# Two-layer sequence model mixing mLSTM, retention and attention with gated feed-forward

A Trainium2 kernel in Tile, and a series of changes to it. Each change is traced through the code, then its result is given.

Each layer projects normalised rows held transposed in `xh` and `xl`, streaming weights through `raw` tiles. Three of the generators given to the `Mixer` (`mlstm`, then `retention`, then `attention`) interleave with the projections, and names in `M.done` decide when each may go on. TensorE runs in program order into two PSUM pools, `psg` with three banks and `psp` with five banks of tag `p`; ScalarE and VectorE empty them into SBUF tiles of tags `S`, `H`, `X` and `stg`. Intermediate results that outlive their slots go through DRAM tiles such as `dr_a`, `dr_v` and `dr_y`. The framework derives semaphore waits from the traced reads and writes of these tiles.

## The inputs

The reference program's inputs, by name, type and shape:

~~~text
x: float32 [1, 512, 1024]
c: float32 [1, 1024]
ctx: float32 [1, 256, 1024]
c_ctx: float32 [1024]
w_mod: float32 [2, 1024, 6144]
b_mod: float32 [2, 6144]
w_in: float32 [2, 1024, 6928]
b_in: float32 [2, 6928]
ret_decay_logit: float32 [2, 2, 4]
ret_gn_g: float32 [2, 512]
attn_qn_g: float32 [2, 64]
attn_kn_g: float32 [2, 64]
mlstm_gn_g: float32 [2, 512]
w_br_ret: float32 [2, 512, 1024]
w_br_att: float32 [2, 512, 1024]
w_br_mlstm: float32 [2, 512, 1024]
w_out: float32 [2, 1024, 1024]
ln1_g: float32 [2, 1024]
ln1_b: float32 [2, 1024]
w_up: float32 [2, 1024, 5632]
conv_w: float32 [2, 3, 5632]
conv_b: float32 [2, 5632]
w_down: float32 [2, 2816, 1024]
ln2_g: float32 [2, 1024]
ln2_b: float32 [2, 1024]
~~~

## The kernel

This version passes the check below. Parts that the changes do not touch are left out, as marked.

~~~python
import contextlib
import functools
import numpy as np
import concourse.bass as bass
import concourse.tile as tile
from concourse import mybir
F32 = mybir.dt.float32
F32R = mybir.dt.float32r
BF = mybir.dt.bfloat16
AF = mybir.ActivationFunctionType
OP = mybir.AluOpType
PSUM = bass.MemoryType.PSUM
DRAM = bass.MemoryType.DRAM
TCKW = dict(schedule_with_timeline_sim=True)
D = 1024
DEPTH = 2
SEQ = 512
CTX = 256
GRID_W = 64
D_FF = 2816
NF = D_FF // 128
EPS = 1e-6
ALPHA = (2.0 * DEPTH) ** 0.25
GROUPS = (5, 5, 6, 6)
GOFF = (0, 5, 10, 16)
O_QR, O_KR, O_VR, O_PR = 0, 256, 512, 1024
O_QA, O_KA, O_VA = 1536, 2048, 2176
O_QM, O_KM, O_VM, O_PM = 2304, 2560, 2816, 3328
O_LI, O_LF, O_G = 3840, 3848, 3856
FM_COLS = ([O_QM, O_QM + 128, O_KM, O_KM + 128] + [O_PM + 128 * i for i in range(4)]
           + [O_QR, O_QR + 128, O_KR, O_KR + 128] + [O_PR + 128 * i for i in range(4)]
           + [O_G + 128 * i for i in range(24)])
B_GL, B_QM, B_KM, B_PM, B_QR, B_KR, B_PR, B_G = 0, 1, 3, 5, 9, 11, 13, 17
TM_COLS = [O_VM, O_VM + 256, O_VR, O_VR + 256, O_QA, O_QA + 256, O_KA]
C_ID, C_DF, C_DB, C_TF, C_TB, C_PF, C_PB = [128 * i for i in range(7)]
C_SEL = 7 * 128
C_MF, C_MB = C_SEL + 512, C_SEL + 640
C_RF = C_MB + 128
C_COS = C_RF + 1024
C_SIN = C_COS + 256
C_POS = C_SIN + 256
C_ND = C_POS + 2
C_SM = C_ND + 4
C_END = C_SM + 8
# ... lines 45 to 83 left out
def layout(inputs):
    f = {k: np.asarray(v) for k, v in inputs.items()}
    A = {}
# ... lines 87 to 130 left out
    return {k: np.ascontiguousarray(v) for k, v in A.items()}
def bc(ap, dim, n):
    shape = list(ap.shape)
    shape.insert(dim, n)
    return ap.unsqueeze(dim).to_broadcast(shape)
class Mixer:
    def __init__(self):
        self.t = 0.0
        self.bg = []
        self.done = set()
    def cost(self, us):
        self.t += us
    def add(self, gen, need=()):
        self.bg.append([gen, set(need), 0.0])
# ... lines 145 to 174 left out
def program(nc, tc, I, OUT):
    from contextlib import ExitStack
    with ExitStack() as es:
        es.enter_context(tc.manual_schedule(engines={mybir.EngineType.PE}))
        _program(es, nc, tc, I, OUT)
def _program(es, nc, tc, I, OUT):
    V, S, G, SP = nc.vector, nc.scalar, nc.gpsimd, nc.sync
    M = Mixer()
    def mm(out, lhsT, rhs, **kw):
        n = 1
        for d in out.shape[1:]:
            n *= d
        r = {F32: 1.7, BF: 0.43}.get(rhs.dtype, 0.425 if n >= 256 else 1.7)
        M.cost(n * r / 1e3)
        nc.tensor.matmul(out, lhsT, rhs, **kw)
    def tr(out, in_):
        M.cost(0.107)
        nc.tensor.transpose(out, in_, ident)
    cst = es.enter_context(tc.tile_pool(name="cst", bufs=1))
    wp = es.enter_context(tc.tile_pool(name="wp", bufs=2))
    xp = es.enter_context(tc.tile_pool(name="xp", bufs=1))
    sp = es.enter_context(tc.tile_pool(name="sp", bufs=1))
    psg = es.enter_context(tc.tile_pool(name="psg", bufs=3, space=PSUM))
    psp = es.enter_context(tc.tile_pool(name="psp", bufs=5, space=PSUM))
    dr = es.enter_context(tc.tile_pool(name="dr", bufs=1, space=DRAM))
    def St(name="s", dt=F32):
        return sp.tile([128, 774], dt, name=name, tag="S", bufs=16)
    def Ht(name="h", dt=F32):
        return sp.tile([128, 512], dt, name=name, tag="H", bufs=12)
    def Xt(name="xres"):
        return sp.tile([128, 6192], F32, name=name, tag="X", bufs=1)
    def stg(name="stg"):
        return wp.tile([128, 768], F32, name=name, tag="stg", bufs=3)
    def small(n, name="sm"):
        return sp.tile([128, 24], F32, name=name, tag="small", bufs=17)[:, :n]
    def pt(name="p"):
        return psp.tile([128, 512], F32, name=name, tag="p")
    def gt(name="g"):
        return psg.tile([128, 512], F32, name=name, tag="g")
    def ctile(shape, name, dt=F32, bufs=1):
        return cst.tile(shape, dt, name=name, tag=name, bufs=bufs)
# ... lines 216 to 231 left out
    bst = ctile([128, 6, 24], "bst")
    V.memset(ones, 1.0)
    G.memset(mhalf, -0.5)
    SP.dma_start(out=bmodT[0], in_=I["bmodT"][0])
    SP.dma_start(out=ident, in_=I["cst"][:, C_ID:C_ID + 128])
    def late_consts():
        SP.dma_start(out=bmodT[1], in_=I["bmodT"][1])
        SP.dma_start(out=selh, in_=I["cst"][:, C_SEL:C_SEL + 512])
        SP.dma_start(out=rf, in_=I["cst"][:, C_RF:C_RF + 1024])
        SP.dma_start(out=nd, in_=I["cst"][:, C_ND:C_ND + 4])
        SP.dma_start(out=pos, in_=I["cst"][:, C_POS:C_POS + 2])
        V.tensor_copy(identb, ident)
        m = Ht("maskf")
        SP.dma_start(out=m[:, :256], in_=I["cst"][:, C_MF:C_MF + 256])
        V.tensor_copy(maskb, m[:, :256])
# ... lines 247 to 251 left out
    V.tensor_scalar(cth, cT.rearrange("p a b -> p (a b)"), 0.5, None, op0=OP.mult)
    V.scalar_tensor_tensor(sc_[:, :, 6:8], ct_t.rearrange("p (a b) -> p a b", b=2), 1.0,
                           cth.rearrange("p (a b) -> p a b", b=2), op0=OP.add, op1=OP.mult)
    dr_x = dr.tile([6, 128, D], F32, name="dr_x")
    dr_g = dr.tile([24, 128, 768], F32, name="dr_g")
    dr_p = [dr.tile([128, 6, 4, 128], F32, name=f"dr_p{i}") for i in range(2)]
    dr_y = [dr.tile([128, 6, 4, 128], F32, name=f"dr_y{i}") for i in range(3)]
    dr_q = [dr.tile([128, 768], F32, name=f"dr_q{i}") for i in range(4)]
    dr_v = [dr.tile([128, 6, 128], F32, name=f"dr_v{i}") for i in range(4)]
    dr_a = dr.tile([6, 128, 768], F32, name="dr_a")
    def wload(src, n=1024):
        raw = wp.tile([128, 1024], F32, name="raw", tag="raw", bufs=5)
        with tc.high_priority():
            M.wdma = SP.dma_start(out=raw[:, :n], in_=src)
        return raw
    def wblock(src, n=1024):
        raw = wload(src, n)
        h = wp.tile([128, 1024], F32R, name="wh", tag="wh", bufs=2)
        l = wp.tile([128, 1024], F32R, name="wl", tag="wl", bufs=2)
        with tc.high_priority():
            S.copy(h[:, :n], raw[:, :n])
            V.tensor_tensor(l[:, :n], raw[:, :n], h[:, :n].bitcast(F32), op=OP.subtract)
        return h, l
    mod_tail = []
    def flush_mod():
        if not mod_tail:
            return
        part = mod_tail[0][1]
        pm = pt("pm")
        for i in range(2):
            mm(pm[:, 8 * i:8 * i + 8], part[:, 128 * i:128 * i + 128], selm, start=True, stop=True)
        p4 = pm[:, :16].rearrange("p (k u s) -> p k u s", k=2, s=2)
        for u, ((l, idx, q), _) in enumerate(mod_tail):
            V.scalar_tensor_tensor(modc[l][:, idx, 2 * q:2 * q + 2], p4[:, :, u], 1.0 if idx in (1, 4) else 0.0,
                                   bc(bmodT[l][:, 8 * idx + 2 * q:8 * idx + 2 * q + 2], 2, 2), op0=OP.add, op1=OP.add)
        mod_tail.clear()
    def mod_unit(l, idx, q):
        u = len(mod_tail) % 4
        pp = pt("pp")
        for half in range(2):
            raw = wload(I["wmod"][l, idx * 4 + q, half]).rearrange("p (k n) -> p k n", k=4)
            for k in range(4):
                mm(pp[32 * k:32 * k + 32, :256], sc_[:, 4 * half + k, 6 - 2 * u:38 - 2 * u], raw[:, k, :],
                   start=(half == 0), stop=(half == 1))
        M.cost(-2.4)
        if len(mod_tail) == 4:
            flush_mod()
        if u == 0:
            part = wp.tile([128, 256], F32, name="part", tag="part", bufs=2)
            S.copy(part, pp[:, :256])
        else:
            part = mod_tail[0][1]
            V.tensor_tensor(part, pp[:, :256], part, op=OP.add)
        mod_tail.append(((l, idx, q), part))
    modq = [(0, i, q) for i in (2, 3, 4, 5) for q in range(4)] + [(1, i, q) for i in range(6) for q in range(4)]
    def tmod(l, idx, n=1):
        for _ in range(n):
            if modq and modq[0][:2] <= (l, idx):
                mod_unit(*modq.pop(0))
    def need_mod(l, idx):
        while modq and modq[0][:2] <= (l, idx):
            mod_unit(*modq.pop(0))
        if any(e[0][:2] <= (l, idx) for e in mod_tail):
            flush_mod()
    def gate_rows(rows, l, idx, nstream, key):
        need_mod(l, idx)
        pend = []
        for s in range(nstream):
            r = []
            rows.append(r)
            for hf in range(2):
                dg = Ht("dg")
                with tc.issue_after(M.xl.ins):
                    V.tensor_tensor(dg.rearrange("p (k f) -> p k f", k=4), bc(ident, 1, 4),
                                    bc(modc[l][:, idx, 4 * hf:4 * hf + 4, s], 2, 128), op=OP.mult)
                pend.append((r, dg))
        yield 4
        for r, dg in pend:
            p = pt("pgr")
            mm(p, ones, dg, start=True, stop=True)
            t = Ht("grow")
            S.copy(t, p)
            r.append(t)
            yield 1
        M.done.add(key)
    def bc_rows(src):
        r = []
        for hf in range(2):
            t = Ht("lnrow")
            SP.dma_start(out=t, in_=src[512 * hf:512 * hf + 512].unsqueeze(0).to_broadcast([128, 512]))
            r.append(t)
        return r
    def rstd_of(var, n, scale=1.0):
        t = small(n, "veps")
        V.tensor_scalar(t, var, scale, EPS, op0=OP.mult, op1=OP.add)
        r = small(n, "rstd")
        G.tensor_tensor(r, t, mhalf[:, :n], op=OP.pow)
        return r
    def stats(pieces):
        st = small(6 * len(pieces), "bst")
        for i, a in enumerate(pieces):
            V.bn_stats(st[:, 6 * i:6 * i + 6], a)
        mv = small(2, "mv")
        V.bn_aggr(mv, st)
        return mv, rstd_of(mv[:, 1:2], 1)
    def to_xT(xn, t, xh, xl, mc, sidx, s, hfs=(0, 1)):
        cols = slice(128 * t, 128 * t + 128)
        for hf in hfs:
            p = pt("ptr")
            for k in range(4):
                tr(p[:, 128 * k:128 * k + 128], xn[hf][:, 128 * k:128 * k + 128])
            m = Ht("mod")
            for k in range(4):
                kk = 4 * hf + k
# ... lines 366 to 375 left out
    def new_xT():
        return (xp.tile([128, 8, 768], F32R, name="xh", tag="xh"), xp.tile([128, 8, 768], F32R, name="xl", tag="xl"))
    def fm(blk, xh, xl, segs, evac, nk=8, kb=0, co=0, w=128):
        h, l = blk
        n = nk * 3
# ... lines 381 to 391 left out
    def tm(srcs, lhs, tiles, nks, evac, hook=None, w=256):
# ... lines 393 to 397 left out
        for src, nk in zip(srcs, nks):
# ... lines 399 to 412 left out
            done += nk
    def x_lhs(xh, xl):
        return lambda k, t, lo: (xl if lo else xh)[:, k, 128 * t:128 * t + 128]
    def evac_bias(out, g, bcol, scale=1.0):
        S.activation(out, g, AF.Identity, bias=bcol, scale=scale)
# ... lines 418 to 438 left out
    def states(C, km, vt, dv, kdf, ca):
        for j in range(2):
            C.append([St(f"C{j}{u}")[:, :6 * dv].rearrange("p (s i e) -> p s i e", s=3, i=2) for u in range(2)])
        of, ob = (4, 5, 0, 1, 2, 3), (5, 4, 3, 2, 1, 0)
        nxt = [{of[i]: of[i + 1] for i in range(5)}, {ob[i]: ob[i + 1] for i in range(5)}]
        for j in range(2):
            V.memset(C[j][1][0:64, 1], 0.0)
            V.memset(C[j][1][64:128, 2], 0.0)
        got = [set(), set()]
        done = [1, 1]
        order = (of, ob)
        seq = (4, 5, 3, 0, 2, 1)
        kds = {}
        def first(c):
            p = pt("pkt")
            for j in range(2):
                tr(p[:, 128 * j:128 * j + 128], km[j][:, 128 * c:128 * c + 128])
            kd = Ht("kd").rearrange("p (h d e) -> p h d e", h=4, d=2)
            for d in range(2):
                V.tensor_tensor(kd[:, :, d, :], p[:, :256].rearrange("p (h e) -> p h e", h=4), bc(kdf(c, d), 2, 64),
                                op=OP.mult)
            kds[c] = kd
        def second(c):
            kd = kds.pop(c)
            for j in range(2):
                u = pt("pU")[:, :2 * dv].rearrange("p (i e) -> p i e", i=2)
                for i in range(2):
                    h = 2 * j + i
                    mm(u[:, i, :], kd[:, h].rearrange("p d e -> p (d e)"), vt[h][:, c * dv:c * dv + dv], start=True, stop=True)
                for d in range(2):
                    if c in nxt[d]:
                        n = nxt[d][c]
                        sl = slice(64 * d, 64 * d + 64)
                        S.copy(C[j][n // 3][sl, n % 3], u[sl])
            for d in range(2):
                got[d].add(c)
                while done[d] < 6 and order[d][done[d] - 1] in got[d]:
                    a, n = order[d][done[d] - 1], order[d][done[d]]
                    sl = slice(64 * d, 64 * d + 64)
                    for h in range(4):
                        j, i = divmod(h, 2)
                        V.scalar_tensor_tensor(C[j][n // 3][sl, n % 3, i, :], C[j][a // 3][sl, a % 3, i, :],
                                               ca(h, a)[sl], C[j][n // 3][sl, n % 3, i, :], op0=OP.mult, op1=OP.add)
                    done[d] += 1
        first(seq[0])
        yield 1.2
        for i in range(6):
            if i < 5:
                first(seq[i + 1])
            second(seq[i])
            yield 3
    def scores(km, qm, c):
        ps = [pt("pSe"), pt("pSo")]
        for h in range(4):
# ... lines 493 to 496 left out
    def mlstm_rows(gl, bfm):
        li, xx, aa, bb, ea, mm_ = St("li"), St("xx"), St("aa"), St("bb"), St("ea"), St("mm")
        for g, a, b in gl:
            evac_bias(li[0:36, a:b], g[0:36], bfm[0:36, B_GL:B_GL + 1])
            evac_bias(xx[0:36, a:b], g[64:100], bfm[64:100, B_GL:B_GL + 1])
        return li, xx, aa, bb, ea, mm_
    def mlstm(l, tiles, qm, km, vm, chunks, nq):
# ... lines 504 to 515 left out
        for c in range(6):
            cs = slice(128 * c, 128 * c + 128)
            V.tensor_tensor_scan(bb[0:4, cs], ones[0:4], xx[0:4, cs], 0.0, op0=OP.mult, op1=OP.add)
            V.tensor_tensor_scan(bb[32:36, cs][:, ::-1], ones[32:36], xx[32:36, cs][:, ::-1], 0.0,
                                 op0=OP.mult, op1=OP.add)
        V.tensor_tensor(ea[r, n], li[r, n], bb[r, n], op=OP.subtract)
# ... lines 522 to 524 left out
        for i in range(6):
            for d, c in ((0, (4, 5, 0, 1, 2, 3)[i]), (1, 5 - i)):
                rr = slice(32 * d, 32 * d + 4)
                a = ea[rr, 128 * c:128 * c + 128]
                m = mx[rr, 128 * c:128 * c + 128]
# ... lines 530 to 533 left out
                col = 128 * c + e
                V.tensor_copy(me[rr, c:c + 1], mx[rr, col:col + 1])
                if i < 5:
                    cn = (4, 5, 0, 1, 2, 3)[i + 1] if d == 0 else 4 - i
                    V.tensor_tensor(mp[rr, cn:cn + 1], bb[rr, col:col + 1], mx[rr, col:col + 1], op=OP.add)
        ai, x2, sc = li, aa, xx
        v6 = lambda t: t.rearrange("p (c t) -> p c t", c=6)
        V.tensor_tensor(v6(ai[r, n]), bc(mp[r], 2, 128), v6(mx[r, n]), op=OP.subtract)
        S.activation(ai[r, n], ai[r, n], AF.Exp)
        G.memset(x2[:, n], 0.0)
        V.tensor_tensor(x2[r, n], bb[r, n], mx[r, n], op=OP.add)
        S.activation(x2[r, n], x2[r, n], AF.Exp, scale=-1.0)
        V.tensor_tensor(v6(x2[64:100, n]), v6(ea[r, n]), bc(me[r], 2, 128), op=OP.subtract)
        S.activation(x2[64:100, n], x2[64:100, n], AF.Exp)
        car = small(6, "car")
        V.tensor_tensor(car[r], mp[r], me[r], op=OP.subtract)
        S.activation(car[r], car[r], AF.Exp)
        yield 27
        for c0, nn in ((0, 4), (4, 2)):
            p = pt("psc")
            for c in range(nn):
                tr(p[:, 128 * c:128 * c + 128], x2[:, 128 * (c0 + c):128 * (c0 + c) + 128])
            S.copy(sc[:, 128 * c0:128 * (c0 + nn)], p[:, :128 * nn])
        p = pt("pca")
        for h in range(4):
            mm(p[:, 6 * h:6 * h + 6], selh[0:36, h, :], car[0:36, :], start=True, stop=True)
        ca = ctile([128, 24], "ca")
        V.tensor_copy(ca, p[:, :24])
        yield "vm"
        sc3 = sc[:, :768].rearrange("p (c r) -> p c r", c=6)
        C = []
        yield from states(C, km, vm, 129, lambda c, d: sc3[:, c, 64 + 32 * d:68 + 32 * d],
                          lambda h, c: ca[:, 6 * h + c:6 * h + c + 1])
        qd = []
        for h in range(4):
            j, r0 = h // 2, 64 * (h % 2)
            q = St("qd")
            for n0, n1 in ((0, 512), (512, nq)):
                if n1 <= n0:
                    continue
                p = pt("pai")
                mm(p[:, :n1 - n0], selh[0:36, h, :], ai[0:36, n0:n1], start=True, stop=True)
                for d in range(2):
                    V.tensor_tensor(q[64 * d:64 * d + 64, n0:n1], qm[j][r0:r0 + 64, n0:n1],
                                    p[64 * d:64 * d + 64, :n1 - n0], op=OP.mult)
            qd.append(q)
            yield 2.2
        yield "pm"
        def expo(c):
            for d in range(2):
                V.tensor_tensor(rf[64 + 32 * d:68 + 32 * d, d].rearrange("p (h t) -> p h t", h=4),
                                bc(mx[32 * d:32 * d + 4, 128 * c:128 * c + 128], 1, 4), bc(nd[32 * d:32 * d + 4], 2, 128),
                                op=OP.mult)
        def stage_a(c):
            cs = slice(128 * c, 128 * c + 128)
            ps = scores(km, qm, c)
            Pd = []
            for d in range(2):
                pe = pt("pE")
                mm(pe, ea[0:100, cs], rf[0:100, d, :], start=True, stop=False)
                mm(pe.rearrange("p (h t) -> p h t", h=4), identb, bc(maskb[:, d], 1, 4), start=False, stop=True)
                w = Ht("w")
                S.activation(w, pe, AF.Exp)
                w4 = w.rearrange("p (j i t) -> p j i t", j=2, i=2)
                for i in range(2):
                    V.tensor_tensor(w4[:, :, i, :], ps[i][:, :256].rearrange("p (j t) -> p j t", j=2), w4[:, :, i, :],
                                    op=OP.mult)
                Pd.append(w)
            return Pd
        def stage_b(c, Pd):
            cs = slice(128 * c, 128 * c + 128)
            hs = Ht("hs")
            for j in range(2):
                pn = [pt("pNf")[:, :258].rearrange("p (i e) -> p i e", i=2), pt("pNb")[:, :258].rearrange("p (i e) -> p i e", i=2)]
                for d in range(2):
                    for i in range(2):
                        h = 2 * j + i
                        mm(pn[d][:, i, :], Pd[d][:, 128 * h:128 * h + 128], vm[h][:, 129 * c:129 * c + 129],
                           start=(i == 0), stop=False, skip_group_check=True)
                for i in range(2):
                    h = 2 * j + i
                    for d in range(2):
                        mm(pn[d][:, i, :], qd[h][64 * d:64 * d + 64, cs], C[j][c // 3][64 * d:64 * d + 64, c % 3, i, :],
                           start=False, stop=True, skip_group_check=True)
                M.cost(-0.45)
                dn, rc = small(4, "dn"), small(4, "rc")
                for d in range(2):
                    S.activation(dn[:, 2 * d:2 * d + 2], pn[d][:, :, 128], AF.Abs)
                V.tensor_tensor(dn.rearrange("p (d i) -> p d i", d=2), dn.rearrange("p (d i) -> p d i", d=2),
                                sc3[:, c, 0:64].rearrange("p (d r) -> p d r", d=2)[:, :, 2 * j:2 * j + 2], op=OP.max)
                V.reciprocal(rc, dn)
                for i in range(2):
                    h = 2 * j + i
                    ho = hs[:, 128 * h:128 * h + 128]
                    S.activation(ho, pn[0][:, i, 0:128], AF.Identity, scale=rc[:, i:i + 1])
                    V.scalar_tensor_tensor(ho, pn[1][:, i, 0:128], rc[:, 2 + i:3 + i], ho, op0=OP.mult, op1=OP.add)
            return head_norm(hs.rearrange("p (h e) -> p h e", h=4))
        expo(chunks[0])
        yield 1.5
        Pd = stage_a(chunks[0])
        prev = None
        for i, c in enumerate(chunks):
# ... lines 636 to 638 left out
            if prev:
                readout(prev[0], 0, prev[1])
            yn = stage_b(c, Pd)
            yield 1.5
            if i + 1 < len(chunks):
                Pd = stage_a(chunks[i + 1])
            prev = (yn, c)
        yield 4.5
# ... lines 647 to 676 left out
    def retention(l, chunks, nq):
        qt, mask, kt, cd = ret_tables(l)
        qr, kr, vr = [], [], []
        for i in range(2):
            t = St("kr")
            SP.dma_start(out=t[:, :768], in_=dr_q[2 + i])
            kr.append(t)
        for i in range(4):
            t = St("vr")
            SP.dma_start(out=t[:, :768], in_=dr_v[i].rearrange("p c e -> p (c e)"))
            vr.append(t)
        for i in range(2):
            t = St("qr")
            SP.dma_start(out=t[:, :nq], in_=dr_q[i][:, :nq])
            qr.append(t)
        yield 11
        C = []
        yield from states(C, kr, vr, 128, lambda c, d: kt[:, d], lambda h, c: cd[:, h:h + 1])
        qd = []
        nch = nq // 128
        for h in range(4):
            j, r0 = h // 2, 64 * (h % 2)
            q = St("qdr")
            for d in range(2):
                V.tensor_tensor(q[64 * d:64 * d + 64, :nq].rearrange("p (c t) -> p c t", c=nch),
                                qr[j][r0:r0 + 64, :nq].rearrange("p (c t) -> p c t", c=nch),
                                bc(qt[r0:r0 + 64, d, j], 1, nch), op=OP.mult)
            qd.append(q)
        def stage_a(c):
            ps = scores(kr, qr, c)
            P_ = Ht("Pr")
            P4 = P_.rearrange("p (j i t) -> p j i t", j=2, i=2)
            m4 = mask.rearrange("p (j i) t -> p j i t", i=2)
            for i in range(2):
                V.tensor_tensor(P4[:, :, i, :], ps[i][:, :256].rearrange("p (j t) -> p j t", j=2), m4[:, :, i, :],
                                op=OP.mult)
            return P_
        def stage_b(c, P_):
            cs = slice(128 * c, 128 * c + 128)
            po = pt("pO")
            for h in range(4):
                j, i = divmod(h, 2)
                mm(po[:, 128 * h:128 * h + 128], P_[:, 128 * h:128 * h + 128], vr[h][:, 128 * c:128 * c + 128],
                   start=True, stop=False)
                mm(po[:, 128 * h:128 * h + 128], qd[h][:, cs], C[j][c // 3][:, c % 3, i, :], start=False, stop=True)
            return head_norm(po.rearrange("p (h e) -> p h e", h=4))
        yield 6
        P_ = stage_a(chunks[0])
        prev = None
        for i, c in enumerate(chunks):
            yield 2.0
            Pn = stage_a(chunks[i + 1]) if i + 1 < len(chunks) else None
            if prev:
                readout(prev[0], 1, prev[1])
            prev = (stage_b(c, P_), c)
            P_ = Pn
        yield 4.5
        readout(prev[0], 1, prev[1])
        M.done.add(f"r{l}")
# ... lines 736 to 752 left out
    def attention(l, qtiles, ydir):
        g, Cg, Sg = rope_tables(l)
        Vt = St("va")
        KH = [St("KH", F32R) for _ in range(2)]
        KL = [St("KL", F32R) for _ in range(2)]
# ... lines 758 to 787 left out
        def whole(gen):
            try:
                while True:
                    next(gen)
            except StopIteration as e:
                return e.value
# ... lines 794 to 814 left out
        def prep(t):
            return normed(t, 0, 8, 0)
        def stack(qn):
# ... lines 818 to 820 left out
            Q = [Ht("Qe", F32R), Ht("Qo", F32R)]
# ... lines 822 to 827 left out
        def score(Q, t, u):
# ... lines 829 to 834 left out
            for si, (a, b) in enumerate(segs):
# ... lines 836 to 838 left out
                V.tensor_reduce(mx[:, si:si + 1], pr[:, :b - a], axis=mybir.AxisListType.X, op=OP.max)
                prs.append(pr)
            ns = len(segs)
            if ns == 2:
# ... lines 843 to 856 left out
            return pe, segs
        def flip(pe, segs):
            PT = St("PT")
            for a, b in segs:
                pq = pt("pPT")
                for kk in range((b - a) // 128):
                    tr(pq[:, 128 * kk:128 * kk + 128], pe[:, a + 128 * kk:a + 128 * kk + 128])
                S.copy(PT[:, a:b], pq[:, :b - a])
            return PT
        def av(po, PTs, gi, k0):
            for j in (2 * gi, 2 * gi + 1):
                for kt in range(k0, 6):
                    for i in range(2):
                        mm(po[64 * i:64 * i + 64, 128 * j:128 * j + 128],
                           Vt[:, 128 * kt + 64 * gi:128 * kt + 64 * gi + 64],
                           PTs[2 * (j - 2 * gi) + i][:, 128 * kt:128 * kt + 128], start=(kt == k0), stop=(kt == 5))
                M.cost(-0.2 * (6 - k0))
        units = [(t, u) for t in qtiles for u in range(8)]
        qn = whole(prep(qtiles[0]))
        yield 7.5
        Q = {qtiles[0]: stack(qn)}
        yield 1.5
        pend = {}
        pts = {}
        po = None
        for n in range(len(units) + 3):
            if n < len(units):
                t, u = units[n]
                pend[n] = score(Q[t], t, u)
                if t != qtiles[-1]:
                    if u == 0:
                        tn = qtiles[qtiles.index(t) + 1]
                        qg = prep(tn)
                    if u < 6:
                        try:
                            next(qg)
                        except StopIteration as e:
                            qn = qn if e.value is None else e.value
            if 2 <= n <= len(units) + 1:
                pts[n - 2] = flip(*pend.pop(n - 2))
            if n >= 3:
                t, u = units[n - 3]
                if u % 4 == 3:
                    if u == 3:
                        po = pt("pAV")
                    av(po, [pts.pop(n - 6 + i) for i in range(4)], u // 4, 0 if t < 4 else 4)
                    if u == 7:
                        if ydir:
                            ydir[0](t, po)
                        else:
                            y = Ht("ya")
                            S.copy(y, po)
                            SP.dma_start(out=dr_y[2][:, t].rearrange("p f t -> p (f t)"), in_=y)
                        M.done.add(f"a{l}.{t}")
            if n < len(units) and units[n][1] == 7 and units[n][0] != qtiles[-1]:
# ... lines 912 to 917 left out
    def brow(l, i):
        t = wp.tile([128, 256], F32, name="brow", tag="brow", bufs=1)
        SP.dma_start(out=t, in_=I["btm"][l, i].unsqueeze(0).to_broadcast([128, 256]))
        return t
    def xsrc(l, t):
        if l == 0:
            return I["x"][128 * t:128 * t + 128] if t < 4 else I["ctx"][128 * (t - 4):128 * (t - 4) + 128]
        return dr_x[t]
    def start_x(xh, xl):
        order = (4, 5, 0, 1, 2, 3)
        xts = {}
        def load(t):
            xt = xts[t] = [Ht("xt"), Ht("xt")]
            src = xsrc(0, t)
            for hf in range(2):
                SP.dma_start(out=xt[hf], in_=src[:, 512 * hf:512 * hf + 512])
# ... lines 934 to 945 left out
        for hf in range(2):
            if hf:
                yield "mods"
            for t in order:
# ... lines 950 to 954 left out
                yield 0 if hf else 0.5
    def finish(key, X, xslot, gname, bname, l, tiles, emit, xT=None, mc=None, sidx=0, mi=None):
        lg, lb = bc_rows(I[gname][l]), bc_rows(I[bname][l])
        prev = None
        def post(t, xn):
            need_mod(*mi[:2])
            tmod(*mi[2:])
            to_xT(xn, t, xT[0], xT[1], mc, sidx, int(t >= 4))
            M.done.add(f"{key}.{t}")
# ... lines 964 to 993 left out
        if prev:
            post(*prev)
        M.done.add(f"{key}.end")
    def accumulate(l, X, xslot, ts, g, q, rows, first, final):
        hf, co = divmod(q, 2)
        i = 0
        while i < len(ts):
# ... lines 1001 to 1003 left out
            t = ts[i]
            tmp = stg()
            t3 = tmp[:, :256 * n].rearrange("p (t c) -> p t c", c=256)
            V.tensor_tensor(t3, g[:, i:i + n], bc(rows[int(t >= 4)][hf][:, 256 * co:256 * co + 256], 1, n), op=OP.mult)
            xs = X[:, xslot(t):xslot(t) + n, 256 * q:256 * q + 256]
            V.scalar_tensor_tensor(xs, xs, ALPHA if first else 1.0, t3, op0=OP.mult, op1=OP.add)
            if final:
                for u in range(t, t + n):
                    V.bn_stats(bst[:, u, 6 * q:6 * q + 6], X[:, xslot(u), 256 * q:256 * q + 256])
            i += n
    LAT, ALL = ((0, 512),), ((0, 512), (512, 768))
    def layer(l, xT, key):
        last = l == DEPTH - 1
        nq = 512 if last else 768
        qseg = LAT if last else ALL
        nqt = nq // 128
        chunks = tuple(range(nqt))
        xh, xl = xT
        bfm = ctile([128, 41], "bfm", bufs=2)
        SP.dma_start(out=bfm, in_=I["bfm"][l])
# ... lines 1024 to 1032 left out
        SP.dma_start(out=conv.rearrange("p a b -> p (a b)"), in_=I["convT"][l])
        def tm_in(i, evac, tiles, hook=None):
            b = brow(l, i)
            yield from tm([I["wtm"][l, i, 0], I["wtm"][l, i, 1]], x_lhs(xh, xl), tiles, (4, 4), lambda ts, g: evac(ts, g, b), hook)
        xin = Xt("xin")
        vm = [xin[:, 774 * h:774 * h + 774] for h in range(4)]
        km_ = [xin[:, 3096 + 768 * i:3864 + 768 * i] for i in range(2)]
        qm_ = [xin[:, 4632 + 768 * i:5400 + 768 * i] for i in range(2)]
        for h in range(4):
            G.memset(vm[h].rearrange("p (c e) -> p c e", c=6)[:, :, 128:129], 1.0)
        def ev_vm(i):
            def ev(ts, g, b):
                for hh in range(2):
                    V.tensor_tensor(vm[2 * i + hh].rearrange("p (c e) -> p c e", c=6)[:, ts[0]:ts[0] + len(ts), 0:128],
                                    g[:, :, 128 * hh:128 * hh + 128], bc(b[:, 128 * hh:128 * hh + 128], 1, len(ts)), op=OP.add)
            return ev
        glt = St("glt")
        G.memset(glt[:, :768], 0.0)
        def tm_vmg(tiles):
            b = brow(l, 1)
            put = ev_vm(1)
            def ev(ts, g):
                put(ts, g[:, :, 0:256], b)
                V.tensor_copy(glt[:, 128 * ts[0]:128 * ts[0] + 128].rearrange("p (a e) -> p a e", a=4)[:, :, 0:4],
                              g[:, 0, 256:272].rearrange("p (a e) -> p a e", a=4))
            cuts = (0, 816, 1632, 2176)
            yield from tm([I["wvg"][l][:, a:b] for a, b in zip(cuts, cuts[1:])], x_lhs(xh, xl), tiles, (3, 3, 2), ev, w=272)
        def ev_vr(i):
            def ev(ts, g, b):
                t = stg()
                n = len(ts)
                t3 = t[:, :256 * n].rearrange("p (t c) -> p t c", c=256)
                V.tensor_tensor(t3, g, bc(b, 1, n), op=OP.add)
                for hh in range(2):
                    SP.dma_start(out=dr_v[2 * i + hh][:, ts[0]:ts[0] + n], in_=t3[:, :, 128 * hh:128 * hh + 128])
            return ev
        def ev_a(i):
            def ev(ts, g, b):
                t = stg()
                n = len(ts)
                t3 = t[:, :256 * n].rearrange("p (t c) -> p t c", c=256)
                V.tensor_tensor(t3, g, bc(b, 1, n), op=OP.add)
                c0 = (0, 256, 512)[i]
                for ti in range(n):
                    SP.dma_start(out=dr_a[ts[ti]][:, c0:c0 + 256], in_=t3[:, ti])
            return ev
        def first_tiles(hf, ts):
            if not hf and ts[0] == 4:
                mod_unit(0, 1, 2)
            for t in ts:
                yield f"{key}.{t}.{hf}"
            if not hf and ts[0] == 4:
                mod_unit(0, 0, 2)
            if not hf and ts[0] == 2:
                mod_unit(0, 0, 3)
                flush_mod()
                with tc.issue_after(M.wdma.ins):
                    late_consts()
                M.done.add("mods")
            if not hf and ts[0] == 0:
                mod_unit(0, 1, 3)
        if l == 0:
            yield from tm_in(0, ev_vm(0), (4, 5, 0, 1, 2, 3), first_tiles)
            for ts in ((4, 5, 0), (1, 2, 3)):
                yield from tm_vmg(ts)
        else:
            for t in (4, 5):
                yield f"{key}.{t}"
            for i in range(2):
                yield from tm_in(2 + i, ev_vr(i), (4, 5))
            for t in (0, 1):
                yield f"{key}.{t}"
            for i in range(2):
                yield from tm_in(2 + i, ev_vr(i), (0, 1))
            for t in (2, 3):
                yield f"{key}.{t}"
            yield from tm_in(0, ev_vm(0), (4, 5, 0, 1, 2, 3))
            for ts in ((4, 5, 0), (1, 2, 3)):
                yield from tm_vmg(ts)
        qm, km = [], []
        for i in range(2):
            t = km_[i]
            km.append(t)
            if i:
                gl = []
                for a, b in ALL:
                    p = pt("pgl")
                    for c in range(a, b, 128):
                        tr(p[:, c - a:c - a + 128], glt[:, c:c + 128])
                    gl.append((p[:, :b - a], a, b))
                M.add(mlstm(l, mlstm_rows(gl, bfm), qm, km, vm, chunks, nq))
            yield from fm(wblock(I["wfm"][l, B_KM - 1 + i]), xh, xl, ALL,
                          lambda g, a, b: evac_bias(t[:, a:b], g, bq[:, B_KM + i:B_KM + i + 1], scale=0.125))
        for i in range(2):
            t = qm_[i]
            qm.append(t)
            yield from fm(wblock(I["wfm"][l, B_QM - 1 + i]), xh, xl, qseg,
                          lambda g, a, b: evac_bias(t[:, a:b], g, bfm[:, B_QM + i:B_QM + i + 1]))
        M.done.add("vm")
        def p_gate(br, f):
            col = (B_PM if br == 0 else B_PR) + f
            def ev(g, a, b):
                t = stg()
                n = b - a
                S.activation(t[:, :n], g, AF.Tanh, scale=0.5, bias=bh[:, col:col + 1])
                if br == 0:
                    V.tensor_scalar(t[:, :n], t[:, :n], 1.0, gnh[:, f:f + 1], op0=OP.add, op1=OP.mult)
                else:
                    u = stg()
                    V.tensor_scalar(u[:, :n], g, bfm[:, col:col + 1], gnh[:, 4 + f:5 + f], op0=OP.add, op1=OP.mult)
                    V.scalar_tensor_tensor(t[:, :n], t[:, :n], 1.0, u[:, :n], op0=OP.add, op1=OP.mult)
                SP.dma_start(out=dr_p[br][:, a // 128:b // 128, f, :], in_=t[:, :n].rearrange("p (c t) -> p c t", t=128))
            yield from fm(wblock(I["wfm"][l, col - 1]), xh, xl, qseg, ev)
        for f in range(4):
            yield from p_gate(0, f)
            tmod(0, 4)
        M.done.add("pm")
        for i in range(2):
            def ev(g, a, b):
                t = stg()
                evac_bias(t[:, :b - a], g, bq[:, B_KR + i:B_KR + i + 1], scale=0.125)
                SP.dma_start(out=dr_q[2 + i][:, a:b], in_=t[:, :b - a])
            yield from fm(wblock(I["wfm"][l, B_KR - 1 + i]), xh, xl, ALL, ev)
            tmod(0, 4)
        for i in range(2):
            def ev(g, a, b):
                t = stg()
                evac_bias(t[:, :b - a], g, bfm[:, B_QR + i:B_QR + i + 1])
                SP.dma_start(out=dr_q[i][:, a:b], in_=t[:, :b - a])
            yield from fm(wblock(I["wfm"][l, B_QR - 1 + i]), xh, xl, qseg, ev)
            tmod(0, 4)
        for i in range(2):
            yield from tm_in(2 + i, ev_vr(i), (2, 3) if l else (0, 1, 2, 3, 4, 5))
        for f in range(4):
            yield from p_gate(1, f)
        M.add(retention(l, chunks, nq), [f"m{l}"])
        yield from tm_in(6, ev_a(2), (0, 1, 2, 3, 4, 5))
        for i in (0, 1):
            yield from tm_in(4 + i, ev_a(i), tuple(range(nqt)))
        M.done.add("qa")
        ydir = []
        M.add(attention(l, chunks, ydir), [f"r{l}"])
        for f in range(24):
            def ev(g, a, b):
                t = stg()
                S.activation(t[:, :b - a], g, AF.Tanh, scale=0.5, bias=bh[:, B_G + f:B_G + f + 1])
                SP.dma_start(out=dr_g[f][:, a:b], in_=t[:, :b - a])
            yield from fm(wblock(I["wfm"][l, B_G - 1 + f]), xh, xl, qseg, ev)
        yh, yl = new_xT()
        def yprep(bi):
            for k in range(4):
                t = stg()
                kk = 4 * (bi % 2) + k
                SP.dma_start(out=t[:, :nq].rearrange("p (c t) -> p c t", t=128), in_=dr_y[bi][:, :nqt, k, :])
                S.copy(yh[:, kk, :nq], t[:, :nq])
                V.tensor_tensor(yl[:, kk, :nq], t[:, :nq], yh[:, kk, :nq].bitcast(F32), op=OP.subtract)
        def yatt(t, y):
            c = slice(128 * t, 128 * t + 128)
            y3 = y.rearrange("p (f t) -> p f t", f=4)
            S.copy(yh[:, 0:4, c], y3)
            V.tensor_tensor(yl[:, 0:4, c], y3, yh[:, 0:4, c].bitcast(F32), op=OP.subtract)
        def yatt_load(t):
            y = stg()[:, :512]
            SP.dma_start(out=y, in_=dr_y[2][:, t].rearrange("p f t -> p (f t)"))
            yatt(t, y)
        zt = None
        zh, zl = [None] * 8, [None] * 8
        def zv(f, a, b):
            if not last:
                return zt[:, 768 * f + a:768 * f + b]
            if b - a == 256:
# ... lines 1204 to 1206 left out
        def split(x):
            return x.rearrange("p (s c) -> p s c", c=256) if last and x.shape[1] == 512 else x
# ... lines 1209 to 1226 left out
                    def ev(g, a, b):
                        z = zv(f, a, b)
                        if bi == 0:
                            V.scalar_tensor_tensor(z, split(gs[:, a:b]), 1.0, split(g), op0=OP.add, op1=OP.mult)
                        else:
                            V.scalar_tensor_tensor(gs[:, a:b], gs[:, a:b], 1.0, g, op0=OP.add, op1=OP.mult)
                            V.tensor_tensor(z, z, split(gs[:, a:b]), op=OP.add)
# ... lines 1234 to 1249 left out
        X = None
# ... lines 1251 to 1261 left out
        for pi, ats in enumerate(aparts):
# ... lines 1263 to 1266 left out
            if pi == 0:
                X = (zt if last else Xt())[:, :6144].rearrange("p (t c) -> p t c", t=6)
# ... lines 1269 to 1329 left out
                    def emit(t, hf):
                        c = slice(512 * hf, 512 * hf + 512)
                        SP.dma_start(out=OUT[128 * t:128 * t + 128, c], in_=X[:, xslot(t), c])
                    M.add(finish(key2, X, xslot, "ln2_g", "ln2_b", l, lt, emit))
                else:
                    def emit(t, hf):
                        if hf:
                            SP.dma_start(out=dr_x[t], in_=X[:, xslot(t)])
# ... lines 1338 to 1381 left out
def kernel(**inputs):
    import concourse.bacc as _bacc
    from concourse.bass_utils import run_bass_kernel_spmd as _run
    A = layout(inputs)
    nc = _bacc.Bacc("TRN2", target_bir_lowering=False, num_devices=1)
    I = {k: nc.dram_tensor(f"in_{k}_dram", a.shape, mybir.dt.from_np(a.dtype), kind="ExternalInput").ap() for k, a in A.items()}
    out = nc.dram_tensor("out_0_dram", (1, SEQ, D), F32, kind="ExternalOutput").ap()
# ... lines 1389 to 1393 left out
~~~

## The check

Each version is built for the chip and then run in the instruction-level simulator with its race detector on. The run must end, and the outputs must be finite and agree with the reference within bounds. A version can fail by a data race (a PSUM bank conflict among them), a semaphore race, a deadlock, NaN or inf, wrong values, a read of memory that it has not written, or a refusal by the build. The simulator fills memory that was never written with NaN and refuses most reads of bytes that still belong to an earlier tile. Tile gives a tile its slot at its first write; tiles of one tag take their slots in the order in which the code first writes them, while other ready work may be reordered; a deadlock over slots is found when the kernel is built.

## Change 1, to the kernel above

~~~diff
--- before.py
+++ after.py
@@ -605,11 +605,6 @@
             hs = Ht("hs")
             for j in range(2):
                 pn = [pt("pNf")[:, :258].rearrange("p (i e) -> p i e", i=2), pt("pNb")[:, :258].rearrange("p (i e) -> p i e", i=2)]
-                for d in range(2):
-                    for i in range(2):
-                        h = 2 * j + i
-                        mm(pn[d][:, i, :], Pd[d][:, 128 * h:128 * h + 128], vm[h][:, 129 * c:129 * c + 129],
-                           start=(i == 0), stop=False, skip_group_check=True)
                 for i in range(2):
                     h = 2 * j + i
                     for d in range(2):
~~~

The change removes from `stage_b` the matmuls of `Pd` with `vm` into `pn`, leaving the `qd` by `C` matmuls with their flags as they were. Two things are to be checked: whether the columns of `pn` that the `start=False` matmuls write have a defined starting state, and whether `hs` and `dn` still receive every term that the reference sums.

`pt` gives every tile tag `p`, and `psp` has `bufs=5`, so each `pn` tile takes a bank that an earlier tile such as `pE`, `pSe` or `pm` has used. After the diff the only matmuls into `pn[d][:, i, :]` are those of `qd` with `C`, under `start=False, stop=True`. The Trainium skill, page "PSUM — Partial Sum Buffer", states that such a matmul adds where the written bit is set and overwrites where it is clear. Earlier tiles leave bits set: the last matmul of `flush_mod` sets columns 8 to 15 of the bank of `pm`, and `pn[d][:, 0, :]` spans columns 0 to 128. No `start=True` into `pn` clears them. The accumulation into `pNf` therefore reads bytes that still belong to an earlier tile, and the simulator refuses it.

`dn` reads column 128 of each half of `pn`, and `hs` reads columns 0 to 127. Both now lack the `Pd` by `vm` sum inside the chunk. That second fault gives wrong numbers, also on a chip, but it shows only when outputs are compared, after the refused read.

Verdict: it reads memory that it has not written, or goes out of bounds.

Result: the version read memory that it had not written, or went out of bounds.

~~~text
RuntimeError: Attempt to read data for psum tensor pNf_1867 (id: 92) accessed memory that's potentially conflicting with
  - pm_1804 (line 211, 
~~~

## Change 2, to the kernel above

~~~diff
--- before.py
+++ after.py
@@ -605,17 +605,13 @@
             hs = Ht("hs")
             for j in range(2):
                 pn = [pt("pNf")[:, :258].rearrange("p (i e) -> p i e", i=2), pt("pNb")[:, :258].rearrange("p (i e) -> p i e", i=2)]
-                for d in range(2):
-                    for i in range(2):
-                        h = 2 * j + i
-                        mm(pn[d][:, i, :], Pd[d][:, 128 * h:128 * h + 128], vm[h][:, 129 * c:129 * c + 129],
-                           start=(i == 0), stop=False, skip_group_check=True)
                 for i in range(2):
                     h = 2 * j + i
                     for d in range(2):
+                        mm(pn[d][:, i, :], Pd[d][:, 128 * h:128 * h + 128], vm[h][:, 129 * c:129 * c + 129],
+                           start=True, stop=False)
                         mm(pn[d][:, i, :], qd[h][64 * d:64 * d + 64, cs], C[j][c // 3][64 * d:64 * d + 64, c % 3, i, :],
-                           start=False, stop=True, skip_group_check=True)
-                M.cost(-0.45)
+                           start=False, stop=True)
                 dn, rc = small(4, "dn"), small(4, "rc")
                 for d in range(2):
                     S.activation(dn[:, 2 * d:2 * d + 2], pn[d][:, :, 128], AF.Abs)
@@ -863,14 +859,14 @@
                     tr(pq[:, 128 * kk:128 * kk + 128], pe[:, a + 128 * kk:a + 128 * kk + 128])
                 S.copy(PT[:, a:b], pq[:, :b - a])
             return PT
-        def av(po, PTs, gi, k0):
-            for j in (2 * gi, 2 * gi + 1):
-                for kt in range(k0, 6):
-                    for i in range(2):
-                        mm(po[64 * i:64 * i + 64, 128 * j:128 * j + 128],
-                           Vt[:, 128 * kt + 64 * gi:128 * kt + 64 * gi + 64],
-                           PTs[2 * (j - 2 * gi) + i][:, 128 * kt:128 * kt + 128], start=(kt == k0), stop=(kt == 5))
-                M.cost(-0.2 * (6 - k0))
+        def av(po, PTs, j, k0):
+            for kt in range(k0, 6):
+                for i in range(2):
+                    gi = (2 * j + i) // 4
+                    mm(po[64 * i:64 * i + 64, 128 * j:128 * j + 128],
+                       Vt[:, 128 * kt + 64 * gi:128 * kt + 64 * gi + 64], PTs[i][:, 128 * kt:128 * kt + 128],
+                       start=(kt == k0), stop=(kt == 5))
+            M.cost(-0.1 * (6 - k0))
         units = [(t, u) for t in qtiles for u in range(8)]
         qn = whole(prep(qtiles[0]))
         yield 7.5
@@ -896,10 +892,10 @@
                 pts[n - 2] = flip(*pend.pop(n - 2))
             if n >= 3:
                 t, u = units[n - 3]
-                if u % 4 == 3:
-                    if u == 3:
+                if u % 2 == 1:
+                    if u == 1:
                         po = pt("pAV")
-                    av(po, [pts.pop(n - 6 + i) for i in range(4)], u // 4, 0 if t < 4 else 4)
+                    av(po, (pts.pop(n - 4), pts.pop(n - 3)), u // 2, 0 if t < 4 else 4)
                     if u == 7:
                         if ydir:
                             ydir[0](t, po)
~~~

The change runs each `stage_b` accumulation group in `pn` to its end before the next, and calls `av` once per pair of units instead of per four. Two things are to be checked: whether each `start=True` in a bank of `pn` leaves the other group's sum correct, and whether `po`, held from `u == 1` to `u == 7`, leaves enough slots of tag `p`.

In the bank of `pNf` the order is now: `Pd` by `vm` into columns 0 to 128 with `start=True`, `qd` by `C` onto them, then the same pair on columns 129 to 257. The Trainium skill, page "PSUM — Partial Sum Buffer", states that a start clears the bank's written bits and not its data. When the start for `i == 1` clears them, the group for `i == 0` has had both its matmuls, so its sum stays. `pNb` is another bank.

For odd `u`, `pts.pop(n - 4)` and `pts.pop(n - 3)` are units `u - 1` and `u`, which are `2*j` and `2*j + 1` for `j = u // 2`. The four calls fill four blocks of 128 columns, and each chain ends at `kt == 5` before the next block starts. The two chains of a block write partitions 0 to 63 and 64 to 127, which are different quadrants, so neither start clears the other's bits. `po` takes one of five slots. `score` keeps one `pr` for each of at most two segments, and `flip` holds one `pPT` until `S.copy`. That is at most four slots in the printed lines, and none of these releases waits for `po` to be emptied.

Verdict: it passes the check.

Result: the version passed the check.

## Change 3, on top of change 2

~~~diff
--- before.py
+++ after.py
@@ -1007,6 +1007,11 @@
                 for u in range(t, t + n):
                     V.bn_stats(bst[:, u, 6 * q:6 * q + 6], X[:, xslot(u), 256 * q:256 * q + 256])
             i += n
+    def accumulate_wide(X, xslot, t, g, hf, rows, first):
+        tmp = stg()[:, :512]
+        V.tensor_tensor(tmp, g, rows[int(t >= 4)][hf], op=OP.mult)
+        xs = X[:, xslot(t), 512 * hf:512 * hf + 512]
+        V.scalar_tensor_tensor(xs, xs, ALPHA if first else 1.0, tmp, op0=OP.mult, op1=OP.add)
     LAT, ALL = ((0, 512),), ((0, 512), (512, 768))
     def layer(l, xT, key):
         last = l == DEPTH - 1
@@ -1092,14 +1097,12 @@
             for ts in ((4, 5, 0), (1, 2, 3)):
                 yield from tm_vmg(ts)
         else:
-            for t in (4, 5):
-                yield f"{key}.{t}"
-            for i in range(2):
-                yield from tm_in(2 + i, ev_vr(i), (4, 5))
-            for t in (0, 1):
-                yield f"{key}.{t}"
-            for i in range(2):
-                yield from tm_in(2 + i, ev_vr(i), (0, 1))
+            for ts in ((4, 5), (0, 1)):
+                for t in ts:
+                    yield f"{key}.{t}"
+                for i in range(2):
+                    yield from tm_in(2 + i, ev_vr(i), ts)
+                yield from tm_in(6, ev_a(2), ts)
             for t in (2, 3):
                 yield f"{key}.{t}"
             yield from tm_in(0, ev_vm(0), (4, 5, 0, 1, 2, 3))
~~~

The change defines `accumulate_wide` and, in the second layer, adds early `tm_in(6, ev_a(2), ts)` passes over four tiles, keeping the later pass over all six. Two things are to be checked: whether the early writes to `dr_a` stay ordered after the first layer's reads and agree with the later ones, and whether `xh` and `xl` hold those tiles when the passes run.

The first layer's `attention` takes tiles 0 to 5 in order, and the scores of tile 5 follow its `prep`, so all of its reads of `dr_a` are traced before its output for tile 5. That output enters the layer's rows through `yatt` or `yatt_load`. The first early pass stands behind `yield f"{key}.{t}"` for tiles 4 and 5, and `post` adds that name after `to_xT` has written the finished tile. The early writes are thus traced after those reads, and since `dr_a` is a pool tile the framework adds the waits. Early and late passes use the same `I["wtm"][l, 6, ...]`, the same `brow(l, 6)` and the same columns 512 to 767. The late one rewrites all six tiles before `M.add(attention(l, chunks, ydir), [f"r{l}"])`.

`x_lhs` reads columns `128 * t` to `128 * t + 127`, so each pass touches only the two tiles whose names it awaited. `xh` and `xl` have one slot each, and the next `new_xT()` comes after the loop over 24 blocks. Nothing calls `accumulate_wide`, so it emits no instruction.

Verdict: it passes the check.

Result: the version passed the check.

## Change 4, to the kernel above

~~~diff
--- before.py
+++ after.py
@@ -258,6 +258,8 @@
     dr_y = [dr.tile([128, 6, 4, 128], F32, name=f"dr_y{i}") for i in range(3)]
     dr_q = [dr.tile([128, 768], F32, name=f"dr_q{i}") for i in range(4)]
     dr_v = [dr.tile([128, 6, 128], F32, name=f"dr_v{i}") for i in range(4)]
+    dr_m = {(l, i, s): dr.tile([D], F32, name=f"dr_m{l}{i}{s}") for l in range(DEPTH) for i in range(2) for s in range(2)}
+    dr_ai = [dr.tile([36, 768], F32, name=f"dr_ai{l}") for l in range(DEPTH)]
     dr_a = dr.tile([6, 128, 768], F32, name="dr_a")
     def wload(src, n=1024):
         raw = wp.tile([128, 1024], F32, name="raw", tag="raw", bufs=5)
@@ -315,25 +317,11 @@
             flush_mod()
     def gate_rows(rows, l, idx, nstream, key):
         need_mod(l, idx)
-        pend = []
         for s in range(nstream):
-            r = []
-            rows.append(r)
-            for hf in range(2):
-                dg = Ht("dg")
-                with tc.issue_after(M.xl.ins):
-                    V.tensor_tensor(dg.rearrange("p (k f) -> p k f", k=4), bc(ident, 1, 4),
-                                    bc(modc[l][:, idx, 4 * hf:4 * hf + 4, s], 2, 128), op=OP.mult)
-                pend.append((r, dg))
-        yield 4
-        for r, dg in pend:
-            p = pt("pgr")
-            mm(p, ones, dg, start=True, stop=True)
-            t = Ht("grow")
-            S.copy(t, p)
-            r.append(t)
-            yield 1
+            SP.dma_start(out=dr_m[l, int(idx == 5), s].rearrange("(k p) -> p k", p=128), in_=modc[l][:, idx, :, s])
+            rows.append(bc_rows(dr_m[l, int(idx == 5), s]))
         M.done.add(key)
+        yield 0
     def bc_rows(src):
         r = []
         for hf in range(2):
@@ -561,22 +549,24 @@
         V.tensor_copy(ca, p[:, :24])
         yield "vm"
         sc3 = sc[:, :768].rearrange("p (c r) -> p c r", c=6)
+        aib = []
+        for j in range(2):
+            for d in range(2):
+                t = St("aib")
+                for i in range(2):
+                    SP.dma_start(out=t[64 * i:64 * i + 64, :nq],
+                                 in_=dr_ai[l][32 * d + 2 * j + i, :nq].unsqueeze(0).to_broadcast([64, nq]))
+                aib.append(t)
         C = []
         yield from states(C, km, vm, 129, lambda c, d: sc3[:, c, 64 + 32 * d:68 + 32 * d],
                           lambda h, c: ca[:, 6 * h + c:6 * h + c + 1])
-        qd = []
-        for h in range(4):
-            j, r0 = h // 2, 64 * (h % 2)
-            q = St("qd")
-            for n0, n1 in ((0, 512), (512, nq)):
-                if n1 <= n0:
-                    continue
-                p = pt("pai")
-                mm(p[:, :n1 - n0], selh[0:36, h, :], ai[0:36, n0:n1], start=True, stop=True)
-                for d in range(2):
-                    V.tensor_tensor(q[64 * d:64 * d + 64, n0:n1], qm[j][r0:r0 + 64, n0:n1],
-                                    p[64 * d:64 * d + 64, :n1 - n0], op=OP.mult)
-            qd.append(q)
+        qd = [St("qd") for _ in range(4)]
+        for j in range(2):
+            for d in range(2):
+                t = aib.pop(0)
+                for i in range(2):
+                    s = slice(64 * i, 64 * i + 64)
+                    V.tensor_tensor(qd[2 * j + i][64 * d:64 * d + 64, :nq], qm[j][s, :nq], t[s, :nq], op=OP.mult)
             yield 2.2
         yield "pm"
         def expo(c):
~~~

The change builds the gate rows through `dr_m` and forms `qd` from `aib` tiles loaded by broadcast from `dr_ai`, replacing matmul broadcasts in both places. Two things are to be checked: whether the `dr_m` round trip keeps the column order of the `grow` tiles, and whether every row of `dr_ai[l]` that the `aib` loads read holds that layer's exponentiated `ai`.

The old path computed `ones` by `dg`, where `dg` is `ident` times `modc`, so column `128*k + f` of half `hf` held `modc[l][f, idx, 4*hf + k, s]`. The new store goes through `rearrange("(k p) -> p k", p=128)`, which puts `modc[l][p, idx, k, s]` at element `128*k + p`. `bc_rows` then cuts elements `512 * hf` to `512 * hf + 511`. The order is the same, and the framework makes each load wait for the store to its `dr_m` tile.

`dr_ai` is a name that this diff introduces, as DRAM tiles of 36 by 768. The diff uses it in one further line, the load `in_=dr_ai[l][32 * d + 2 * j + i, :nq]`, which asks for rows 0 to 3 and 32 to 35. The exponentiated `ai` is written in place by `S.activation(ai[r, n], ai[r, n], AF.Exp)` and stays in SBUF; no DMA carries it to `dr_ai`. The first `aib` load in layer 0, with `nq` equal to 768, thus reads DRAM that was never written, so it reads NaN for 64 partitions that would be multiplied into `qd[0]`; the other loads would do the same to the rest of `qd`.

Verdict: it produces NaN or inf.

Result: the version produced NaN or inf.

~~~text
NonfiniteError: dr_ai0_129 has 49152 nan elements, 100%
~~~

## Change 5, on top of change 2

~~~diff
--- before.py
+++ after.py
@@ -605,13 +605,17 @@
             hs = Ht("hs")
             for j in range(2):
                 pn = [pt("pNf")[:, :258].rearrange("p (i e) -> p i e", i=2), pt("pNb")[:, :258].rearrange("p (i e) -> p i e", i=2)]
+                for d in range(2):
+                    for i in range(2):
+                        h = 2 * j + i
+                        mm(pn[d][:, i, :], Pd[d][:, 128 * h:128 * h + 128], vm[h][:, 129 * c:129 * c + 129],
+                           start=(i == 0), stop=False, skip_group_check=True)
                 for i in range(2):
                     h = 2 * j + i
                     for d in range(2):
-                        mm(pn[d][:, i, :], Pd[d][:, 128 * h:128 * h + 128], vm[h][:, 129 * c:129 * c + 129],
-                           start=True, stop=False)
                         mm(pn[d][:, i, :], qd[h][64 * d:64 * d + 64, cs], C[j][c // 3][64 * d:64 * d + 64, c % 3, i, :],
-                           start=False, stop=True)
+                           start=False, stop=True, skip_group_check=True)
+                M.cost(-0.45)
                 dn, rc = small(4, "dn"), small(4, "rc")
                 for d in range(2):
                     S.activation(dn[:, 2 * d:2 * d + 2], pn[d][:, :, 128], AF.Abs)
@@ -892,10 +896,10 @@
                 pts[n - 2] = flip(*pend.pop(n - 2))
             if n >= 3:
                 t, u = units[n - 3]
-                if u % 2 == 1:
-                    if u == 1:
+                if u % 4 == 3:
+                    if u == 3:
                         po = pt("pAV")
-                    av(po, (pts.pop(n - 4), pts.pop(n - 3)), u // 2, 0 if t < 4 else 4)
+                    av(po, [pts.pop(n - 6 + i) for i in range(4)], u // 4, 0 if t < 4 else 4)
                     if u == 7:
                         if ydir:
                             ydir[0](t, po)
~~~

The change restores the earlier matmul order and flags in `stage_b`, and makes `attention` call `av` once per four units with four `PTs` and `u // 4`. Two things are to be checked: whether one `start=True` per bank of `pn` serves both column groups, and whether the `av` calls fill all four column blocks of `po` from the matching `PTs`.

For each `d` the matmul with `i == 0` has `start=True`, which clears the written bits of that bank and writes columns 0 to 128. The one with `i == 1` has `start=False`, finds clear bits at columns 129 to 257 and overwrites them. The later `qd` by `C` matmuls find set bits in both groups and add. `pNf` and `pNb` are separate banks, so one start per bank serves both groups.

`av` still has the signature `av(po, PTs, j, k0)` and writes one block, `128 * j` to `128 * j + 127`. It is now called twice per query tile: `u // 4` is 0 at `u == 3` and 1 at `u == 7`. Only columns 0 to 255 of `po` are written. The evacuation after `u == 7`, `S.copy(y, po)` or `yatt`, reads all 512. Columns 256 to 511 still belong to an earlier tile of tag `p`, such as a `pPT`, and the read of `pAV` is refused. A second fault is that block 1 takes `PTs[0]` and `PTs[1]` of units 4 and 5 instead of units 2 and 3; it would show only in the values, later.

Verdict: it reads memory that it has not written, or goes out of bounds.

Result: the version read memory that it had not written, or went out of bounds.

~~~text
RuntimeError: Attempt to read data for psum tensor pAV_5264 (id: 265) accessed memory that's potentially conflicting with
  - pPT_5135 (line 211, 
~~~

## Change 6, on top of change 2

~~~diff
--- before.py
+++ after.py
@@ -1161,14 +1161,26 @@
             yield from tm_in(2 + i, ev_vr(i), (2, 3) if l else (0, 1, 2, 3, 4, 5))
         for f in range(4):
             yield from p_gate(1, f)
+            tmod(0, 4)
         M.add(retention(l, chunks, nq), [f"m{l}"])
-        yield from tm_in(6, ev_a(2), (0, 1, 2, 3, 4, 5))
+        yield from tm_in(6, ev_a(2), (2, 3) if l else (0, 1, 2, 3, 4, 5))
         for i in (0, 1):
             yield from tm_in(4 + i, ev_a(i), tuple(range(nqt)))
         M.done.add("qa")
         ydir = []
         M.add(attention(l, chunks, ydir), [f"r{l}"])
+        ypre = {}
+        def yload():
+            for k in range(4 if last else 2):
+                ypre[k] = []
+                for a in range(0, nqt, 4):
+                    b = min(a + 4, nqt)
+                    t = Ht("ypre")[:, :128 * (b - a)]
+                    SP.dma_start(out=t.rearrange("p (c t) -> p c t", t=128), in_=dr_y[0][:, a:b, k, :])
+                    ypre[k].append((t, 128 * a, 128 * b))
         for f in range(24):
+            if f == 20:
+                yload()
             def ev(g, a, b):
                 t = stg()
                 S.activation(t[:, :b - a], g, AF.Tanh, scale=0.5, bias=bh[:, B_G + f:B_G + f + 1])
~~~

The change limits the second layer's `tm_in(6, ev_a(2), ...)` to tiles 2 and 3, adds `tmod` calls, and loads parts of `dr_y[0]` into `ypre` tiles at `f == 20`. Two things are to be checked: whether columns 512 to 767 of `dr_a` hold the current layer's values for all six tiles, and whether `yload` reads only written blocks of `dr_y[0]`.

`ev_a(2)` sets `c0` to 512, and `TM_COLS[6]` is `O_KA`, whose 256 columns are the attention keys and, from `O_VA`, the values. With `l == 0` the pass covers all six tiles, so columns 512 to 767 of `dr_a` are fully written by the first layer. With `l == 1` it covers `(2, 3)` only. The passes in the `else` branch write `dr_v`, `vm` and `glt`, and the passes `ev_a(0)` and `ev_a(1)` write columns 0 to 511. Tiles 0, 1, 4 and 5 therefore keep the first layer's keys and values. In the second layer every query tile has `t < 4`, so `k0` is 0 and `av` sums over six key tiles, four of them stale. All bytes were written and all accesses are ordered, so nothing is refused.

`yload` fills four `ypre` tiles of tag `H` in each layer. The name is new and nothing reads the tiles, so their contents reach no output. Whether `readout` has written these blocks by `f == 20` rests on the pacing of the `Mixer`, which is not printed; blocks not yet written would be NaN in the first layer. The added `tmod(0, 4)` only moves modulation units earlier. The stale keys and values give wrong attention rows.

Verdict: it gives wrong values.

Result: the version gave wrong values.

~~~text
output 0 (1, 512, 1024): relative error 3.800e-02 (under 2e-2 is asked for); farthest at (0, 455, 136): -1.2866758108139038 for -0.8332188129425049
~~~

## Change 7, to the kernel above

~~~diff
--- before.py
+++ after.py
@@ -258,6 +258,8 @@
     dr_y = [dr.tile([128, 6, 4, 128], F32, name=f"dr_y{i}") for i in range(3)]
     dr_q = [dr.tile([128, 768], F32, name=f"dr_q{i}") for i in range(4)]
     dr_v = [dr.tile([128, 6, 128], F32, name=f"dr_v{i}") for i in range(4)]
+    dr_m = {(l, i, s): dr.tile([D], F32, name=f"dr_m{l}{i}{s}") for l in range(DEPTH) for i in range(2) for s in range(2)}
+    dr_ai = [dr.tile([36, 768], F32, name=f"dr_ai{l}") for l in range(DEPTH)]
     dr_a = dr.tile([6, 128, 768], F32, name="dr_a")
     def wload(src, n=1024):
         raw = wp.tile([128, 1024], F32, name="raw", tag="raw", bufs=5)
@@ -315,25 +317,11 @@
             flush_mod()
     def gate_rows(rows, l, idx, nstream, key):
         need_mod(l, idx)
-        pend = []
         for s in range(nstream):
-            r = []
-            rows.append(r)
-            for hf in range(2):
-                dg = Ht("dg")
-                with tc.issue_after(M.xl.ins):
-                    V.tensor_tensor(dg.rearrange("p (k f) -> p k f", k=4), bc(ident, 1, 4),
-                                    bc(modc[l][:, idx, 4 * hf:4 * hf + 4, s], 2, 128), op=OP.mult)
-                pend.append((r, dg))
-        yield 4
-        for r, dg in pend:
-            p = pt("pgr")
-            mm(p, ones, dg, start=True, stop=True)
-            t = Ht("grow")
-            S.copy(t, p)
-            r.append(t)
-            yield 1
+            SP.dma_start(out=dr_m[l, int(idx == 5), s].rearrange("(k p) -> p k", p=128), in_=modc[l][:, idx, :, s])
+            rows.append(bc_rows(dr_m[l, int(idx == 5), s]))
         M.done.add(key)
+        yield 0
     def bc_rows(src):
         r = []
         for hf in range(2):
@@ -540,6 +528,7 @@
         v6 = lambda t: t.rearrange("p (c t) -> p c t", c=6)
         V.tensor_tensor(v6(ai[r, n]), bc(mp[r], 2, 128), v6(mx[r, n]), op=OP.subtract)
         S.activation(ai[r, n], ai[r, n], AF.Exp)
+        SP.dma_start(out=dr_ai[l], in_=ai[r, n])
         G.memset(x2[:, n], 0.0)
         V.tensor_tensor(x2[r, n], bb[r, n], mx[r, n], op=OP.add)
         S.activation(x2[r, n], x2[r, n], AF.Exp, scale=-1.0)
@@ -561,6 +550,14 @@
         V.tensor_copy(ca, p[:, :24])
         yield "vm"
         sc3 = sc[:, :768].rearrange("p (c r) -> p c r", c=6)
+        aib = []
+        for j in range(2):
+            for d in range(2):
+                t = St("aib")
+                for i in range(2):
+                    SP.dma_start(out=t[64 * i:64 * i + 64, :nq],
+                                 in_=dr_ai[l][32 * d + 2 * j + i, :nq].unsqueeze(0).to_broadcast([64, nq]))
+                aib.append(t)
         C = []
         yield from states(C, km, vm, 129, lambda c, d: sc3[:, c, 64 + 32 * d:68 + 32 * d],
                           lambda h, c: ca[:, 6 * h + c:6 * h + c + 1])
~~~

The change builds the gate rows through `dr_m`, stores `ai` to `dr_ai`, and loads `aib` tiles from it while `qd` is still formed through `pai`. Two things are to be checked: whether the four `aib` tiles obtain and release slots of tag `S` without blocking `C` or `qd`, and whether the rows read back from `dr_m` match the order of `modc`.

Tag `S` has `bufs=16`. When the `aib` loads come, `mlstm_rows` has taken six slots and `glt` one, so four `aib` tiles make at most eleven. The four `C` tiles raise this to fifteen and the first `qd` takes the sixteenth. An `aib` tile has only its two loads as accessors, because `qd` is still built from `pai`. Those loads need `SP.dma_start(out=dr_ai[l], in_=ai[r, n])`, which needs only the `AF.Exp` before it; nothing there waits for `C` or `qd`. The `aib` slots therefore come free for the remaining three `qd` tiles, and rows, `glt`, `C` and `qd` together need at most fifteen. In tag `H`, `gate_rows` now takes two tiles per stream where it took four.

The store to `dr_m` places `modc[l][p, idx, k, s]` at element `128*k + p`, and `bc_rows` reads elements `512 * hf` onward, which is the column order that `ones` by `dg` gave. The Trainium skill, page "DMA: Bandwidth & Descriptors", states that two DMAs of one queue are ordered only by the completion semaphore. The framework places that wait, because `dr_m` is a pool tile with a traced write and read.

Verdict: it passes the check.

Result: the version passed the check.
